# A change to a kernel

A Trainium2 kernel in raw Bass. Each change is traced through the code before it is run; then its result is given, and at the end why.

## The inputs

From the reference program:

~~~python
D_MODEL = 2048
BATCH = 1
SEQ = 256
DEPTH = 2
SSM_WIDTH = D_MODEL // 2
SSM_GROUP = 16
SSM_GROUPS = SSM_WIDTH // SSM_GROUP
SSM_STATE = 64
ATTN_WIDTH = D_MODEL - SSM_WIDTH
HEAD_DIM = 64
ATTN_HEADS = ATTN_WIDTH // (2 * HEAD_DIM)
MIX_WIDTH = SSM_WIDTH + ATTN_WIDTH
IN_WIDTH = 2 * SSM_WIDTH + 4 * ATTN_WIDTH
ROPE_THETA = 10000.0
Q_BLOCK = 128
NORM_EPS = 1e-6
DT_MIN = 1e-3
DT_MAX = 1e-1
DEPTH_2 = 1
CHUNK = 64
PLE_DIM = 256
RW_HEADS = 16
RW_HEAD_DIM = 64
RW_WIDTH = RW_HEADS * RW_HEAD_DIM
RW_DECAY_LORA = 64
RW_A_LORA = 64
RW_GATE_LORA = 160
RW_GN_EPS = 64e-5
RW_COLS = 3 * RW_WIDTH + RW_DECAY_LORA + RW_A_LORA + RW_GATE_LORA
RW_SPLITS = (RW_WIDTH, 2 * RW_WIDTH, 3 * RW_WIDTH, 3 * RW_WIDTH + RW_DECAY_LORA, 3 * RW_WIDTH + RW_DECAY_LORA + RW_A_LORA)
MLA_HEADS = 8
MLA_Q_RANK = 512
MLA_KV_RANK = 512
MLA_NOPE = 128
MLA_ROPE = 64
MLA_V = 128
MLA_COLS = MLA_Q_RANK + MLA_KV_RANK + MLA_ROPE
ROPE_BASE = 10000.0
GATE_COLS = 2 * D_MODEL
D_FF = 5632
def setup_inputs(seed=0):
    out = dict(first_inputs(seed))
    for name, value in second_inputs(seed + 1).items():
        if name != "x":
            out[name + "_2"] = value
    return out
def setup_inputs(seed=0):
    import zlib
    import numpy as np
    out = dict(_drawn_inputs(seed))
    spreads = {}
    factors = {'norm_g': 6.398,
     'ssm_a_re': 64.0,
     'ssm_a_im': 58.544,
     'ssm_b_re': 64.0,
     'ssm_b_im': 64.0,
     'ssm_c_re': 64.0,
     'ssm_c_im': 64.0,
     'ssm_log_step': 64.0,
     'b_glu': 8.0,
     'lam_q1': 3.916,
     'lam_k1': 8.0,
     'lam_q2': 8.0,
     'sub_g': 8.0,
     'rw_w2_2': 28.853,
     'rw_lnx_w_2': 32.752,
     'rw_lnx_b_2': 34.368,
     'mla_q_norm_2': 8.0,
     'mla_kv_norm_2': 8.0,
     'post_mix_norm_2': 3.713,
     'pre_ffn_norm_2': 3.775,
     'conv_b_2': 3.839,
     'post_ffn_norm_2': 18.195,
     'ple_norm_2': 23.62,
     'rw_k_k_2': 3.755,
     'rw_k_a_2': 2.902,
     'rw_r_k_2': 2.995}
    for name, (base, spread) in spreads.items():
        noise = np.random.default_rng([zlib.crc32(name.encode()), seed]).standard_normal(out[name].shape)
        drawn = base * np.exp(spread * noise) if base else spread * noise
        out[name] = __import__('jax').numpy.asarray(drawn.astype(out[name].dtype))
    for name, factor in factors.items():
        out[name] = (out[name] * factor).astype(out[name].dtype)
    return out
~~~

## The kernel

This version passes the check below. Parts that the changes do not touch are left out, as marked.

~~~python
import math
from contextlib import ExitStack
import numpy as np
import concourse.bass as bass
from concourse import mybir
F32 = mybir.dt.float32
FR = mybir.dt.float32r
I32 = mybir.dt.int32
ALU = mybir.AluOpType
ACT = mybir.ActivationFunctionType
AX = mybir.AxisListType.X
MUL, ADD, SUB, MAX, MIN = ALU.mult, ALU.add, ALU.subtract, ALU.max, ALU.min
# ... lines 13 to 17 left out
]
PCOL = {}
NPAR = 0
for _n, _c in PARAMS:
    PCOL[_n] = NPAR
# ... lines 23 to 30 stand in the diff
NCON = 0
for _n, _c in CONSTS:
    CCOL[_n] = NCON
    NCON += _c
LAM_INIT = [0.8 - 0.6 * math.exp(-0.3 * l) for l in range(2)]
EXPMH = math.exp(-0.5)
GELU_C = math.sqrt(2.0 / math.pi)
def const_array():
    p = np.arange(128)
    s, t = p[:, None], p[None, :]
    c = np.zeros((128, NCON), np.float32)
    def put(name, a):
        n = dict(CONSTS)[name]
        c[:, CCOL[name]:CCOL[name] + n] = np.asarray(a, np.float32).reshape(128, -1) if np.ndim(a) else a
    put("ident", np.eye(128))
# ... lines 46 to 48 left out
            rot[m + 32, m] = -1
        else:
            rot[m - 32, m] = 1
    put("rot", rot)
    put("ones", 1.0)
# ... lines 54 to 67 stand in the diff
    put("ph1", np.where(top, 0.25, 0))
    put("ph2", np.where(top, 0.5, 0.25))
    put("ph1r", np.where(top, math.pi / 2, 0))
    put("ph2r", np.where(top, math.pi, math.pi / 2))
    put("hpi", math.pi / 2)
    put("eps", 1e-6)
    put("gneps", 64e-5)
    put("kk9", np.broadcast_to(np.arange(9), (128, 9)))
    put("c8", np.broadcast_to(np.arange(32) * 8, (128, 32)))
    put("quad", p[:, None] % 32 == np.arange(3)[None, :])
    put("nsgn", np.where(top, -1, 1))
    put("cm", np.broadcast_to(np.arange(32) > 0, (128, 32)))
# ... lines 80 to 82 left out
NS = 4
HALF = 1024
# ... lines 85 to 87 left out
class Cursor:
    def __init__(self, at):
        self.at = at
    def alloc(self, n):
        assert not self.at < N1 < self.at + n
        self.at += n
        assert self.at <= N1 + N2, self.at
        return self.at - n
_c = Cursor(0)
RING = _c.alloc(NR * UNIT)
# ... lines 98 to 103 stand in the diff
GP = _c.alloc(16)
RS = _c.alloc(256)
RS2 = _c.alloc(256)
LAM = _c.alloc(4)
CA = _c.alloc(16)
TMP = _c.alloc(1024)
BASE = _c.at
ACC = _c.alloc(1024)
IM, R8, ARE, AIM, STP, RE, TH, T1, T2, CO, SI, EM1 = (_c.alloc(64) for _ in range(12))
P1, P2, PK = (_c.alloc(576) for _ in range(3))
BC0, GS = _c.alloc(512), _c.alloc(256)
CC1, VV, VX1, WI1, TM, KS = (_c.alloc(n) for n in (576, 512, 512, 512, 576, 240))
CAZ = _c.alloc(547)
CT1 = _c.alloc(512)
ZZ, ZY = _c.alloc(256), _c.alloc(256)
WI2 = _c.alloc(512)
APR = _c.alloc(768)
APT, ASM, ANM, ASS, AMH = ACC + 512, ACC + 896, ACC + 904, ACC + 912, ACC + 916
_c = Cursor(N1)
UT, U8, QT, KT, VT_ = (_c.alloc(2048) for _ in range(5))
GB, FREE = _c.alloc(512), _c.alloc(512)
QR, QI, NCOL = _c.alloc(64), _c.alloc(64), _c.alloc(4)
KB, VB, PQ = VT_, VT_ + 512, VT_ + 1024
XT, YT, SN = CON + CCOL["spare"], SI, QR
GPM = CA
RSH = CON + CCOL["spare"]
SETS = ((CC1, VX1, WI1, CT1, CT1 + 128, CT1 + 256, CT1 + 384), (PK, FREE, WI2, ARE, ARE + 128, ARE + 256, ARE + 384))
_c = Cursor(BASE)
AR, BK, Y, G = (_c.alloc(n) for n in (4096, 4096, 2048, 2048))
KPE, KPZ, LO, GD, GD2 = (_c.alloc(256) for _ in range(5))
PL, OMM, OKA, W0H = (_c.alloc(n) for n in (64, 27, 8, 16))
TMPS = _c.at
DD, OO, MBT, DT, MRK, EE, D2, D2T = (_c.alloc(n) for n in (512, 512, 768, 512, 512, 512, 512, 512))
Q0T, QTT, BTM = (_c.alloc(n) for n in (768, 768, 1024))
KTT, KE, VTK = (_c.alloc(256) for _ in range(3))
KNR, VR, CQR = _c.alloc(32), _c.alloc(32), _c.alloc(4)
_c = Cursor(TMPS)
LD, CU, AA, KK, RT1, RT2 = (_c.alloc(256) for _ in range(6))
LW = DT
STS = (DD, OO)
QN, QP, KN, VV2 = AR, AR + 2048, BK, BK + 2048
SQK = D2
SQY = (MBT, DT, D2, D2T)
CQ, CQH = Q0T, BTM + 768
MPR, MPT, MSM, MNM = TMPS + 1024, TMPS + 1408, TMPS + 1792, TMPS + 1800
GT = TMPS
MO = AR
_c = Cursor(BASE)
FO, FT, EM, PP = (_c.alloc(n) for n in (4096, 1536, 4096, 512))
FH = NF
SQF = N1 + 5632 + 6 * 256
def mix_tile(n):
    return (Y if n < 8 else G - 2048) + 256 * n
class Mem:
    def __init__(self, nc, ctx):
        self.ar = ctx.enter_context(nc.sbuf_tensor("arena", [128, N1], F32))
        self.fr = ctx.enter_context(nc.sbuf_tensor("rounded", [128, NF], FR))
        with nc.sbuf_tensor("upper", [128, N2], F32) as up:
# ... lines 162 to 164 left out
        self.scr_u = nc.dram_tensor("scr_u", (2, 1024, 256), F32).ap()
        self.scr_y = nc.dram_tensor("scr_y", (2, 1024, 256), F32).ap()
        self.scr_g = nc.dram_tensor("scr_g", (56, 128, 256), F32).ap()
        self.scr_k = nc.dram_tensor("scr_k", (2, 128, 240), F32).ap()
        self.scr_z = nc.dram_tensor("scr_z", (2, 16, 128, 256), F32).ap()
    @staticmethod
    def steps(dims):
        ap, step = [], 1
        for d in reversed(dims):
            if isinstance(d, tuple):
                ap.append([d[0], d[1]])
            else:
                ap.append([step, d])
                step *= d
        return ap[::-1]
    def V(self, off, *dims, p0=0, np_=128):
        t, n, o = (self.ar, N1, off) if off < N1 else (self.up, N2, off - N1)
        return bass.AP(tensor=t, offset=p0 * n + o, ap=[[n, np_]] + self.steps(dims))
    def R(self, off, *dims, np_=128):
        t, n, o = (self.fr, NF, off) if off < NF else (self.upr, N2, off - NF)
        return bass.AP(tensor=t, offset=o, ap=[[n, np_]] + self.steps(dims))
    def B(self, bank, off, *dims, p0=0, np_=128):
        return bass.AP(tensor=self.ps, offset=p0 * 4096 + bank * 512 + off, ap=[[4096, np_]] + self.steps(dims))
    def par(self, name, j=0, np_=128, p0=0):
        return self.V(PAR + PCOL[name] + j, 1, np_=np_, p0=p0)
# ... lines 190 to 196 stand in the diff
        return self.R(HS + 1024 * g, 1024), self.R(HS + 4096 + 1024 * g, 1024)
    def up_tile(self, at, j):
        return self.R(NF + at - N1 + 256 * j, 256)
    def FP(self, k):
# ... lines 201 to 203 left out
PHASES = {"u": 1, "z": 3, "rope": 3, "v": 3, "ga": 1, "gb": 4, "xa": 1, "xo": 3, "xf": 3, "rw": 3, "kpe": 3, "cq": 3, "gate": 2,
          "qn": 1, "qp": 3, "kn": 1, "v2": 3, "brw": 1, "bmla": 3, "mo": 2, "up0": 4, "up1": 5, "e": 1, "d0": 1,
          "d1": 3, "pg": 4}
BANK_FREE = {"u": "ev_act", "z": "ev_dve", "rope": "ev_dve", "v": "ev_act2", "ga": "ev_act", "gb": "ev_act",
             "xa": "ev_dve", "xo": "ev_dve", "xf": "ev_dve", "rw": "ev_rs", "kpe": "ev_dve", "cq": "ev_rs", "gate": "ev_rs", "qn": "ev_act",
             "qp": "ev_dve", "kn": "ev_act", "v2": "ev_act2", "brw": "ev_dve", "bmla": "ev_dve", "mo": "ev_act",
             "up0": "ev_rs", "up1": "ev_rs", "e": "ev_act", "d0": "ev_act", "d1": "ev_dve", "pg": "ev_act"}
TAKES = {"z": (0,), "rope": (0,), "v": (0,), "xo": (1,), "xf": (0, 1), "rw": (0,), "kpe": (0,), "cq": (0, 1), "gate": (0,), "qp": (0,),
         "v2": (0,), "mo": (0,), "up0": (0,), "up1": (0,), "d1": (1,), "pg": (0, 2)}
GIVES = {"z": {2: (0, "sl")}, "rope": {2: (0, "ropes")}, "v": {1: (0, "ev_pe")}, "xo": {2: (1, "sum_dve")},
         "xf": {2: (0, "sum_pool"), 3: (1, "sum_pool")}, "rw": {2: (0, "ev_dve")},
         "kpe": {2: (0, "ropes")}, "cq": {2: (1, "sum_dve"), 3: (0, "sl")}, "gate": {1: (0, "sl")},
         "qp": {2: (0, "ropes")}, "v2": {1: (0, "ev_pe")}, "mo": {2: (0, "sum_dve")}, "up0": {2: (0, "ev_dve")}, "up1": {2: (0, "ev_dve")}, "d1": {2: (1, "sum_dve")},
         "pg": {1: (0, "em_dve"), 3: (2, "sum_dve")}}
def kind_of(name, n):
# ... lines 219 to 230 left out
    return {"w_outa": "xa", "w_outm": "xo", "w_brw": "brw", "w_bmla": "bmla", "w_out2": "mo", "w_ple": "e", "w_pg": "pg",
# ... lines 232 to 247 left out
        self.o, self.name, self.l, self.n, self.bank, self.before = o, name, l, n, bank, before
        self.kind = "xf" if (name, l) == ("w_outm", 1) else kind_of(name, n)
        self.slots = {}
class Timeline:
# ... lines 252 to 282 left out
        self.items, at = [], 0
# ... lines 284 to 292 left out
        self.place, self.before, user = [], [], [-1] * 8
# ... lines 294 to 340 left out
        before, self.bank_user[b] = self.bank_user.get(b), user
# ... lines 342 to 371 left out
    def follow(self, bank=None):
# ... lines 373 to 484 left out
        for half in range(2):
# ... lines 486 to 514 left out
        for half in range(2):
# ... lines 516 to 627 left out
    def run(self):
# ... lines 629 to 697 left out
        gf, gk = self.final(), self.keys()
# ... lines 699 to 703 left out
        self.drain(gf, gk)
# ... lines 705 to 734 left out
        def rows(g):
            for k in range(4 * g, 4 * g + 4):
                self.add("hf", k)
            if g < 3:
                self.scaled("mo", g + 1)
# ... lines 740 to 784 left out
    def then_inc(self, sem, *keys):
        p = self.port
        p.signals.count(sem, 1, p.name, *keys)
        p.n[sem] = p.n.get(sem, 0) + 1
        self.told = sem, p.n[sem]
        if self.ins is not None:
            self.ins.then_inc(p.signals.sems[sem], 1)
# ... lines 792 to 796 left out
    def wait_ge(self, sem, key):
        if self.e is not None:
            self.wait_value(sem, self.signals.value[sem, key])
# ... lines 800 to 803 left out
    def settle(self):
        if self.newest.told is None:
            self.newest.then_inc(self.name + "_step")
        if self.e is not None:
            self.wait_value(*self.newest.told)
    def put(self, ins):
        self.newest = Op(self, ins)
        return self.newest
# ... lines 812 to 815 left out
    def tt(self, o, a, b, op):
        return self.put(self.e and self.e.tensor_tensor(o, a, b, op))
# ... lines 818 to 822 left out
        return self.put(self.e and self.e.scalar_tensor_tensor(out=o, in0=a, scalar=s, in1=b, op0=o1, op1=o2))
# ... lines 824 to 833 left out
    def act(self, o, a, f, bias=None, scale=1.0, accum=None):
        kw = {} if accum is None else {"accum_out": accum}
        if f != ACT.Copy:
            kw["bias"] = self.m.con("zero", np_=o.ap[0][1], p0=o.offset // o.ap[0][0]) if bias is None else bias
        return self.put(self.e and self.e.activation(o, a, f, scale=scale, **kw))
    def mm(self, o, l, r, start, stop):
        return self.put(self.e and self.e.matmul(o, l, r, start=start, stop=stop, skip_group_check=True))
# ... lines 841 to 880 left out
def parted(m, tag, j):
# ... lines 882 to 892 left out
    src, to = (UT, U8) if tag[0] == "ys" else (QT, KT)
    return (m.up_tile(to, j), m.up_tile(src, j)), src + 256 * j, (tag[0], tag[1], j)
U4 = [(hd, hf) for hd in range(2) for hf in range(2)]
def tensor_program(pe, m, tl, D):
    V, R, B, con = m.V, m.R, m.B, m.con
    def mm(t, k, p, b8):
        if k == 0:
            bank_ready(pe, tl, t.before)
        (r1, r2), key = moving(m, t.name, t.l, k)
        pe.wait_ge("rhs", key)
        pe.wait_ge("w_hi", p)
        M = 32 if (t.name, t.n) == ("w_in2", 26) else 128
        off = p % NS * 2 * HALF + b8 * 128
        o = B(t.bank, 0, 256, np_=M)
        pe.mm(o, R(off, M), r1, k == 0, False)
        pe.mm(o, R(off, M), r2, False, False)
        pe.wait_ge("w_lo", p)
        x = pe.mm(o, R(off + HALF, M), r1, False, k == t.nk - 1)
        told = [("out", t.o)] * (k == t.nk - 1) + [("half", p)] * (b8 == 7)
        if told:
            x.then_inc("mm", *told)
# ... lines 914 to 963 left out
    def rmsf():
        pe.wait_ge("sum_dve", ("hf", 3))
        pe.wait_ge("x_dve", ("mo", 3))
# ... lines 967 to 971 left out
        for i, at in enumerate((RS, RS2)):
# ... lines 973 to 995 left out
    def s5_run(l, b, i):
# ... lines 997 to 1012 left out
        if i == 2:
            pe.wait_ge("s5_act", ("xt", l, b))
            pe.tr(B(3, 256, 128), V(XT, 128))
            for h in range(2):
                x = pe.mm(B(3, 384, 128, p0=64 * h, np_=64), V(XT + 64 - 64 * h, 64), con("ident"), True, True)
            x.then_inc("s5_pe", ("xs", l, b))
        if i == 4:
            pe.wait_ge("s5_wi", (l, b, 3))
            pe.wait_ge("s5_dve", ("sn", l, b))
            for g in range(4):
                pe.mm(B(3, 128, 128, p0=32 * g, np_=32), u(g), V(WI + g * 128, 128), True, False)
            for g in range(4):
                x = pe.mm(B(3, 128, 128, p0=32 * g, np_=32), V(SN + g * 32, 32), V(CC + g * 144 + 16, 128), False, True)
# ... lines 1026 to 1029 left out
    def att(l, h, i):
        q, k = QT + 256 * h, KB + 256 * (h % 2)
        if i == 0:
# ... lines 1033 to 1037 left out
            for mp, bank in ((0, 5), (1, 6)):
                if h or l:
                    pe.wait_ge(("att_act", "att_dve")[mp], (("yn", "y")[mp],) + ((l, h - 1) if h else (0, 7)))
                for qb in range(2):
                    nk = 128 * (qb + 1)
                    x = pe.mm(B(bank, 128 * qb, nk), V(q + 128 * qb, 128, p0=64 * mp, np_=64),
                              V(k, nk, p0=64 * mp, np_=64), True, True)
# ... lines 1045 to 1057 left out
        if i == 13:
            pe.wait_ge("att_act", ("yn", l, h))
            for qb in range(2):
                x = pe.tr(B(6, 128 * qb, 128), V(APR + 128 * qb, 128))
            x.then_inc("att_pe", ("yt", l, h))
# ... lines 1063 to 1083 stand in the diff
            pe.mm(B(3, 0, 256), V(LW, 128, np_=64), V(LO, 256, np_=64), True, True)
            pe.mm(B(4, 0, 256), V(LW, 128, p0=64, np_=64), V(LO, 256, p0=64, np_=64), True, True).then_inc("rw_pe", ("d", i))
            over(6, 0, KNR + 2 * i).then_inc("rw_pe", ("kk", i))
            pe.wait_ge("rw_dve", "gd")
            pe.mm(B(5, 0, 256), V(LW + 128, 128), V(GD, 256), True, False)
            pe.mm(B(5, 0, 256), V(LW + 256, 128, np_=32), V(GD2, 256, np_=32), False, True).then_inc("rw_pe", ("g", i))
        if s == 3:
            pe.wait_ge("rw_act", ("ld", i))
            pe.wait_ge("rw_dve", ("rk", i))
# ... lines 1093 to 1106 stand in the diff
                bank_ready(pe, tl, tl.bank7)
            for hf in range(2):
                pe.tr(B(7, 128 * hf, 128), V(Af + 128 * hf, 128))
            for hf in range(2):
                x = pe.tr(B(7, 256 + 128 * hf, 128), V(Bf + 128 * hf, 128))
# ... lines 1112 to 1120 stand in the diff
            for hf in range(2):
                x = pe.tr(B(7, 256 + 128 * hf, 128), V(Vf + 128 * hf, 128))
            x.then_inc("rw_pe", ("tkv", i))
        if s == 6:
            pe.wait_ge("rw_dve", ("mrk", i))
            four(3, DT, DD).then_inc("rw_pe", ("s1", i))
            four(4, DD, DT).then_inc("rw_pe", ("s2", i))
        if s == 7:
            pe.wait_ge("rw_act", ("d2t", i))
            four(5, D2T, EE).then_inc("rw_pe", ("e1", i))
            four(3, D2T, D2).then_inc("rw_pe", ("s3", i))
            four(4, D2, D2T).then_inc("rw_pe", ("s4", i))
        if s == 8:
            pe.wait_ge("rw_act", ("d4t", i))
            pe.wait_ge("rw_dve", ("e1", i))
            four(5, DT, EE).then_inc("rw_pe", ("e2", i))
            four(4, DD, DT).then_inc("rw_pe", ("s5", i))
        if s == 9:
            pe.wait_ge("rw_act", ("d8t", i))
            pe.wait_ge("rw_dve", ("e2", i))
# ... lines 1141 to 1173 stand in the diff
        pe.wait_ge("rw_dve", ("st", c - 1))
        if c < 7:
            for i in range(8):
                for hd, p in enumerate(rows):
                    x = pe.mm(B(3 + hd, 64 * i, 64, **p), V(BK + 512 * i + 64 * c, 64, **p), V(before + 64 * i, 64, **p), True, True)
            x.then_inc("rw_pe", ("tf", c))
        pe.wait_ge("rw_dve", ("ys", c - 1))
        for i in range(8):
            for hd, p in enumerate(rows):
                x = pe.mm(B(5 + hd, 32 * i, 32, **p), V(before + 64 * i, 64, **p), V(G + 256 * i + 32 * c, 32, **p), True, True)
        x.then_inc("rw_pe", ("ty", c))
    def heads(bank, at, squares):
        for th in range(2):
            x = pe.mm(B(bank, at + 16 * th, 2), V(squares + 128 * th, 128), V(CON + CCOL["blk"], (64, 2)), True, True)
        return x
    def over(bank, at, columns):
        for th in range(2):
            for hd in range(2):
                x = pe.mm(B(bank, at + 128 * th, 128, p0=64 * hd, np_=64), V(columns + 16 * th + hd, (0, 64)), con("ident"), True, True)
        return x
    def kk(i):
        pe.wait_ge("s5_act", ("ks", 1, 15))
        pe.wait_ge("rw_act", ("ksq", i))
        heads(4, 2 * i, SQK + 256 * i).then_inc("rw_pe", ("ksq", i))
    def rw_post(i, s):
        if s == 0:
# ... lines 1200 to 1202 left out
            for h in range(2):
                x = pe.mm(B(3 + i % 2, 256 * h, 256), con("blk"), V(Y + 512 * i + 256 * h, 256), True, True)
            x.then_inc("rw_pe", ("mean", i))
        if s == 1:
            pe.wait_ge("rw_act", ("sq", i))
# ... lines 1208 to 1217 left out
    def cq_norm(s):
        if s == 0:
            for n in range(8):
                pe.wait_ge("sum_dve", ("ev", tl.out_of["w_in2", 0, 28 + n].o))
            pe.wait_ge("rw_act", ("y", 2))
            for a, at in enumerate((RS, RS2)):
# ... lines 1224 to 1274 left out
def scalar_program(act, m, tl, D):
    V, R, B, con, par = m.V, m.R, m.B, m.con, m.par
    def begin():
# ... lines 1278 to 1282 left out
        act.wait_ge("mod_dve", "zero")
# ... lines 1284 to 1286 left out
    def hi(p):
        item, src = half_at(tl, p)
        act.wait_ge(f"ring{tl.place[item]}", item)
        if p >= NS:
            act.wait_ge("mm", ("half", p - NS))
        act.act(R(p % NS * 2 * HALF, HALF), V(src, HALF), ACT.Copy).then_inc("w_hi", p)
    row = [None]
    def modrow(l, j, u, bank):
# ... lines 1295 to 1298 left out
        act.act(V(ACC, 512), B(bank, 0, 512), ACT.Copy).then_inc("mod_act", ("row", (l, j)))
# ... lines 1300 to 1313 left out
        act.act(V(RSH, 256), B(3, 0, 256), ACT.Sqrt, bias=V(LAM, 1), scale=1.0 / 2048)
        act.act(V(RS, 256), B(3, 256, 256), ACT.Sqrt, bias=con("eps"), scale=1.0 / 2048).then_inc("norm_act", ("sqrt", "h2"))
# ... lines 1316 to 1321 left out
    def hf(k):
        act.wait_ge("x_dve", ("mo", k // 4))
# ... lines 1324 to 1329 left out
        act.act(V(RS, 256), B(3, 0, 256), ACT.Sqrt, bias=con("eps"), scale=1.0 / 2048).then_inc("norm_act", ("sqrt", "hf"))
# ... lines 1331 to 1344 left out
    def part(tag, j):
        to, src, key = parted(m, tag, j)
# ... lines 1347 to 1364 left out
        act.act(to[0], V(src, 256), ACT.Copy).then_inc("part_act", key)
    def s5_setup(l, i, part):
        if part:
            return
        if i == 0:
            act.wait_ge("l_s5", l)
            act.act(V(STP, 64), V(STP, 64), ACT.Exp).then_inc("s5_act", ("step", l))
# ... lines 1372 to 1393 left out
    def s5_sine(l, p):
# ... lines 1395 to 1398 left out
        act.act(both(ARE + 256), both(ARE + 256), ACT.Sin, scale=con("sgn")).then_inc("s5_act", ("ph", l, p))
    def s5_run(l, b, i):
        for at, pe_key, to, src, key in ((1, "x", XT, 0, "xt"), (5, "y", YT, 128, "yt"), (7, "yu", U8 + 128 * b, 0, "y")):
            if i == at:
                act.wait_ge("s5_pe", (pe_key, l, b))
                act.act(V(to, 128), B(3, src, 128), ACT.Copy).then_inc("s5_act", (key, l, b))
# ... lines 1405 to 1435 left out
    def rw_first():
        act.wait_ge("ev_dve", ("ev", tl.out_of["w_in2", 0, 26].o))
        act.act(V(LO, 256, np_=64), V(LO, 256, np_=64), ACT.Tanh)
        act.act(V(GD, 256), V(GD, 256), ACT.Tanh, scale=0.5)
        act.act(V(GD2, 256, np_=32), V(GD2, 256, np_=32), ACT.Tanh, scale=0.5).then_inc("rw_act", "lora")
    def kk(i):
        act.wait_ge("ev_dve", ("ev", tl.out_of["w_in2", 0, 8 + i].o))
        act.act(V(SQK + 256 * i, 256), V(rw_place(8 + i), 256), ACT.Square, scale=par("k_k", i)).then_inc("rw_act", ("ksq", i))
    def kkn():
        act.wait_ge("rw_pe", ("ksq", 7))
        act.act(V(KNR, 32), B(4, 0, 32), ACT.Sqrt).then_inc("rw_act", "kn")
    bonus = {}
    def rw(i, s, slot):
        if s == 1:
            act.wait_ge("rw_pe", ("d", i))
            act.act(V(LD, 256), B(3, 0, 256), ACT.Tanh, bias=V(W0H + i, 1), scale=0.5)
            act.act(V(AA, 256), B(4, 0, 256), ACT.Tanh, bias=V(W0H + 8 + i, 1), scale=0.5).then_inc("rw_act", ("ld", i))
        if s == 3:
            bonus[i] = V(TMP + 256 * slot[0], 256)
            act.wait_ge("rw_dve", ("ld2", i))
            act.act(V(RT1, 256), V(CU, 256), ACT.Exp)
            act.act(V(RT2, 256), V(CU, 256), ACT.Exp, scale=-1.0)
            act.act(V(LD, 256), V(LD, 256), ACT.Exp).then_inc("rw_act", ("ex", i))
        if s == 4:
# ... lines 1460 to 1493 stand in the diff
            act.act(V(SQY[i], 512), V(Y + 512 * i, 512), ACT.Square).then_inc("rw_act", ("sq", i))
    def rw_std():
        act.wait_ge("rw_pe", ("var", 3))
        act.act(V(VR, 32), B(5, 0, 32), ACT.Sqrt, bias=con("gneps"), scale=1.0 / 64).then_inc("rw_act", "std")
# ... lines 1498 to 1517 left out
    def square(t, src, sem):
        act.wait_ge(sem, ("ev", t.o))
        s = tile_ready(act, t.slots[max(t.slots)])
        act.act(V(s, 256), V(src, 256), ACT.Square).then_inc("sq_act", ("ev", t.o))
    def ev(t, ph):
        n, b, l, key = t.n, t.bank, t.l, ("ev", t.o)
# ... lines 1524 to 1538 left out
        elif t.kind in ("v", "v2") and ph == 2:
            hd = (n - 8) // 4
            if t.kind == "v" and hd >= 2:
                act.wait_ge("att_pe", ("o", l, hd - 2))
            o = V(VB + 256 * (hd % 2), 2, 128) if t.kind == "v" else V(VV2 + 128 * (n - 8), (1024, 2), (1, 128))
# ... lines 1544 to 1590 left out
        elif t.kind in ("up0", "up1"):
            j, part = n // 2, n % 2
            if ph == 1:
                act.wait_ge("ev_rs", key)
                if j:
                    act.wait_ge("f_dve", ("gf"[part], j - 1))
# ... lines 1597 to 1627 left out
def vector_program(dve, m, tl, D):
    V, R, B, con, par = m.V, m.R, m.B, m.con, m.par
# ... lines 1630 to 1660 left out
    def low(dst, src, key):
        dve.wait_ge("part_act", key)
        hi, lo = dst
        dve.tt(lo, src, hi.bitcast(F32), SUB).then_inc("rhs", key)
    def begin():
        dve.memset(V(LAM, 1), 0.0).then_inc("mod_dve", "zero")
# ... lines 1667 to 1675 left out
    def lo(p):
        item, src = half_at(tl, p)
        dve.wait_ge("w_hi", p)
        off = p % NS * 2 * HALF
        dve.tt(R(off + HALF, HALF), V(src, HALF), R(off, HALF).bitcast(F32), SUB).then_inc("w_lo", p)
    def modend(l, j, bank, group):
        dve.wait_ge("mod_pe", ("col", (l, j)))
        at = 48 * l + 4 * (j - group + 1)
# ... lines 1684 to 1700 left out
        dve.tt(V(QT, 2, np_=64), V(PAR + PCOL["lam"], 2, np_=64), V(PAR + PCOL["lam"] + 2, 2, np_=64), MUL)
# ... lines 1702 to 1710 left out
    def tables(which, i):
# ... lines 1712 to 1718 left out
        sin_arg(V(COS, 256), V(t + 256, 256), V(t + 512, 256), 0.25, con("hpi")).then_inc("table_dve", (which, 0))
        sin_arg(V(SIN, 256), V(t + 256, 256), V(t + 512, 256), 0.0, con("zero")).then_inc("table_dve", (which, 1))
# ... lines 1721 to 1752 left out
    def part(tag, j):
        to, src, key = parted(m, tag, j)
        low(to, V(src, 256), key)
    def s5_setup(l, i, part):
        if i == 1 and part == 0:
            dve.wait_ge("s5_act", ("step", l))
# ... lines 1759 to 1761 left out
        if i == 1 and part == 1:
            dve.settle()
            dve.tt(V(TM, 64, 9), V(IM, (1, 64), (0, 9)), V(CON + CCOL["kk9"], (0, 64), (1, 9)), MUL)
            dve.tt(V(PK, 64, 9), V(RE, (1, 64), (0, 9)), V(CON + CCOL["kk9"], (0, 64), (1, 9)), MUL).then_inc("s5_dve", ("arg", l))
# ... lines 1766 to 1778 left out
        if i == 3 and part == 3:
            bounded(V(P1, 576), con("ph1r")).then_inc("s5_dve", ("p", l, 0))
# ... lines 1781 to 1784 left out
        if i == 4 and part == 2:
            bounded(V(P2, 576), con("ph2r")).then_inc("s5_dve", ("p", l, 1))
        if i == 5 and part == 0:
            sin_arg(V(CO, 64), V(IM, 64), V(T1, 64), 0.25, con("hpi")).then_inc("s5_dve", ("trig", l, 0))
        if i == 5 and part == 1:
            sin_arg(V(SI, 64), V(IM, 64), V(T1, 64), 0.0, con("zero")).then_inc("s5_dve", ("trig", l, 1))
# ... lines 1791 to 1865 left out
    def s5_phase(l, p):
# ... lines 1867 to 1869 left out
        chunks = lambda name: V(CON + CCOL[name], (0, 2), (0, 4), (1, 32))
# ... lines 1871 to 1912 left out
    def att(l, h, i):
        if i == 1:
            for mp in range(2):
                dve.wait_ge("att_pe", ("s", l, h, mp))
            dve.tt(V(APR, (384, 2), (256, 2), (1, 128)), B(5, 0, (512, 2), (256, 2), (1, 128)),
                   V(CON + CCOL["caus"], (0, 2), (0, 2), (1, 128)), ADD)
# ... lines 1919 to 1949 left out
        dve.memset(V(KPZ, 256, np_=64), 0.0).then_inc("rw_dve", "init")
    def rw_first():
        dve.wait_ge("rw_act", "lora")
        dve.ts(V(GD, 256), V(GD, 256), 0.5, 0.5, MUL, ADD)
        dve.ts(V(GD2, 256, np_=32), V(GD2, 256, np_=32), 0.5, 0.5, MUL, ADD).then_inc("rw_dve", "gd")
    def kkn():
        dve.wait_ge("rw_act", "kn")
        dve.ts(V(KNR, 32), V(KNR, 32), 1e-12, None, MAX)
        dve.settle()
        dve.recip(V(KNR, 32), V(KNR, 32)).then_inc("rw_dve", "kr")
# ... lines 1960 to 1967 stand in the diff
            dve.settle()
            dve.scan(V(CU, 256), con("scm"), V(LD, 256))
            dve.ts(V(AA, 256), V(AA, 256), 0.5, 0.5, MUL, ADD).then_inc("rw_dve", ("aa", i))
            t = tile_ready(dve, slot)
            dve.wait_ge("rw_pe", ("g", i))
            dve.copy(V(t, 256), B(5, 0, 256)).then_inc("rw_dve", ("gs", i))
        if s == 2:
            dve.wait_ge("rw_pe", ("kk", i))
            dve.stt(V(KK, 256), V(Kf, 256), par("k_k", i), B(6, 0, 256), MUL, MUL)
# ... lines 1977 to 1979 left out
            dve.tt(V(Kf, 256), V(Kf, 256), V(RT2, 256), MUL)
            dve.settle()
            dve.stt(V(D2, 256), V(Rf, 256), par("r_k", i), V(Kf, 256), MUL, MUL).then_inc("rw_dve", ("rk", i))
            dve.tt(V(LD, 256), V(CU, 256), V(LD, 256), SUB).then_inc("rw_dve", ("ld2", i))
        if s == 3:
# ... lines 1985 to 1987 left out
            dve.wait_ge("rw_act", ("ex", i))
            dve.tt(V(Rf, 256), V(Rf, 256), V(RT1, 256), MUL)
            dve.copy(V(PL + 8 * i, 8), V(RT1 + 31, (32, 8)))
            dve.stt(V(Af, 256), V(KK, 256), -1.0, V(LD, 256), MUL, MUL)
            dve.tt(V(Kf, 256), V(Kf, 256), V(RT2, 256), MUL)
            dve.tt(V(KK, 256), V(KK, 256), V(AA, 256), MUL)
            dve.settle()
# ... lines 1995 to 2035 stand in the diff
            dve.wait_ge("rw_act", ("y", 7))
            dve.wait_ge("rw_dve", ("af", 7))
            dve.copy(V(STS[0], 8, 64), V(AR, (512, 8), (1, 64))).then_inc("rw_dve", ("st", 0), ("ys", 0))
        rows = [dict(p0=64 * hd, np_=64) for hd in range(2)]
        if c < 7:
            dve.wait_ge("rw_pe", ("tf", c))
            for hd, p in enumerate(rows):
                dve.tt(V(D2, 8, 64, **p), B(3 + hd, 0, 8, 64, **p), V(PL + c, (8, 8), (0, 64), **p), MUL)
            dve.settle()
            dve.tt(V(after, 8, 64), V(D2, 8, 64), V(AR + 64 * c, (512, 8), (1, 64)), ADD).then_inc("rw_dve", ("st", c))
        dve.wait_ge("rw_pe", ("ty", c))
        for hd, p in enumerate(rows):
            y = V(Y + 32 * c, (256, 8), (1, 32), **p)
            x = dve.tt(y, y, B(5 + hd, 0, 8, 32, **p), ADD)
        x.then_inc("rw_dve", ("ys", c))
    def rw_post(i, s):
        y = V(Y + 512 * i, 512)
# ... lines 2053 to 2055 left out
        if s == 2:
# ... lines 2057 to 2061 left out
            for h in range(2):
                yh = V(Y + 512 * i + 256 * h, 256)
# ... lines 2064 to 2067 left out
    def rw_std():
        dve.wait_ge("rw_act", "std")
# ... lines 2070 to 2074 left out
    def cq(k):
        g, src = k // 4, V(CQ + 256 * k, 256)
        dve.wait_ge("mla_act", "cqb")
        dve.wait_ge(f"l_cq{g}", g)
        dve.stt(src, src, V(PAR + PCOL[("q_norm", "kv_norm")[g]] + k % 4, 1), V((RS, RS2)[g], 256), MUL,
# ... lines 2080 to 2105 left out
    def scale(tag, g):
        src, stream, sem = {"mo": (MO, "w_out2", "ev_act"), "fo": (FO, "w_down1", "g_act"), "em": (EM, "w_pg", "g_act")}[tag]
# ... lines 2108 to 2111 left out
    def post(tag, g):
        src, x = {"mo": MO, "fo": FO, "em": EM}[tag], V(X + 1024 * g, 1024)
        dve.wait_ge("norm_dve", ("scaled", tag, g))
        dve.tt(x, x, V(src + 1024 * g, 1024), ADD).then_inc("x_dve", (tag, g))
# ... lines 2116 to 2124 left out
    def ev(t, ph):
# ... lines 2126 to 2138 left out
        elif t.kind in ("rope", "qp", "kpe") and ph == 2:
            if t.kind == "rope":
                hd = (n - 8) // 4
                o = V(KB + 256 * (hd % 2) if (n - 8) % 4 else QT + 256 * hd, 256)
                if (n - 8) % 4 and hd >= 2:
                    dve.wait_ge("att_pe", ("s", l, hd - 2, 1))
# ... lines 2145 to 2152 left out
            if t.kind == "kpe":
# ... lines 2154 to 2156 left out
                dve.memset(V(KPE, 256, p0=64, np_=64), 0.0).then_inc("kpe_dve", 0)
# ... lines 2158 to 2256 left out
def gpsimd_program(pool, m, tl, D):
    V = m.V
# ... lines 2259 to 2261 left out
    def begin():
        pool.dma(V(QT + 8, 256).bitcast(I32), D["pos1"], "l_pos", 1)
        pool.memset(V(AMH, 2), -0.5).then_inc("att_pool", "half")
        pool.wait_ge("att_pool", "half")
# ... lines 2266 to 2277 left out
    def s5_prep(l, b, i):
# ... lines 2279 to 2287 left out
        if i == 8:
            pool.wait_ge("s5_taps", (l, b))
            for g in range(4):
                rows = bass.AP(tensor=m.scr_k.tensor, offset=m.scr_k.offset + (128 * (b % 2) + 32 * g) * 240,
                               ap=[[16, 8], [240, 16], [1, 128]])
                pool.dma(V(WI + 128 * g, 128), rows, "s5_wi", (l, b, g))
    def s5_y(l, half):
        pool.wait_ge("s5_act", ("y", l, 8 * half + 7))
# ... lines 2296 to 2299 left out
    def s5_yr(l, half):
        pool.wait_ge(f"s5_y8{half}", (l, 7))
        src = m.scr_y[l, 512 * half:512 * half + 512].rearrange("(j p) t -> p j t", p=128)
# ... lines 2303 to 2320 left out
    def rw(i, s, slot):
        if s in (1, 3):
            pool.wait_ge("rw_dve" if s == 1 else "rw_act", ("gs" if s == 1 else "bo", i))
# ... lines 2324 to 2332 left out
        for place, at, sem in ((b, 40, f"l_bo{i % 2}"), (g, 32, f"l_gg{i % 2}")):
# ... lines 2334 to 2400 left out
def sync_program(sp, m, tl, D, out):
    V = m.V
# ... lines 2403 to 2415 left out
    def s5_u8(l, half):
        for j in range(4 * half, 4 * half + 4):
            sp.wait_ge(f"u{j}", l)
        for q in range(8):
            src = bass.AP(tensor=m.scr_u.tensor, offset=m.scr_u.offset + l * 262144 + half * 131072 + (7 - q) * 32,
# ... lines 2421 to 2478 left out
def arrange(i):
# ... lines 2480 to 2488 left out
    src = {
# ... lines 2490 to 2554 left out
~~~

## The check

Each version is built for the chip and then run in the instruction-level simulator with its race detector on. The run must end, and the outputs must be finite and agree with the reference within bounds. A version can fail by a data race, a semaphore race, a deadlock, NaN or inf, wrong values, a read of memory that it has not written, or a refusal by the build. The simulator fills memory that was never written with NaN and refuses most reads of bytes that still belong to an earlier tile.

## Change 1, to the kernel above

~~~diff
--- before.py
+++ after.py
@@ -23,8 +23,8 @@
     NPAR += _c
 CONSTS = [
     ("ident", 128), ("rot", 128), ("ones", 128), ("blk", 128), ("spare", 128), ("caus", 128), ("chk", 128),
-    ("m16s", 128), ("mo", 128), ("m32i", 128), ("m16t", 128), ("m32t", 128), ("scm", 256), ("id64", 64),
-    ("ch4", 4), ("invf", 1), ("sgn", 1), ("ph1", 1), ("ph2", 1), ("ph1r", 1), ("ph2r", 1), ("hpi", 1), ("zero", 1),
+    ("m16s", 32), ("mo", 32), ("m32i", 32), ("m16t", 32), ("m32t", 32), ("i32", 32), ("scm", 256), ("id64", 64),
+    ("invf", 1), ("sgn", 1), ("ph1", 1), ("ph2", 1), ("ph1r", 1), ("ph2r", 1), ("hpi", 1), ("zero", 1),
     ("eps", 1), ("gneps", 1), ("kk9", 9), ("c8", 32), ("cm", 32), ("nsgn", 1), ("quad", 3),
 ]
 CCOL = {}
@@ -54,14 +54,15 @@
     put("blk", s // 64 == t // 64)
     put("caus", np.where(t <= s, 0, -1e30))
     put("chk", np.where(t // 64 <= s // 64, 0, -1e30))
-    put("m16s", (s < t) & (s // 16 == t // 16))
-    put("mo", (s < t) & (s // 32 == t // 32) & (s // 16 != t // 16))
-    put("m32i", (s <= t) & (s // 32 == t // 32))
-    put("m16t", (t < s) & (s // 16 == t // 16))
-    put("m32t", (t < s) & (s // 32 == t // 32))
+    i, j = s % 32, np.arange(32)[None, :]
+    put("m16s", (i < j) & (i // 16 == j // 16))
+    put("mo", (i < j) & (i // 16 != j // 16))
+    put("m32i", i <= j)
+    put("m16t", (j < i) & (i // 16 == j // 16))
+    put("m32t", j < i)
+    put("i32", i == j)
     put("scm", np.broadcast_to(np.arange(256) % 32 != 0, (128, 256)))
     put("id64", p[:, None] % 64 == np.arange(64)[None, :])
-    put("ch4", p[:, None] // 32 == np.arange(4)[None, :])
     put("invf", np.float32(10000.0) ** (-(p % 32).astype(np.float32) / np.float32(32)))
     top = p < 64
     put("sgn", np.where(top, 1, -1))
@@ -98,6 +99,7 @@
 X = _c.alloc(4096)
 PAR = _c.alloc(NPAR)
 CON = _c.alloc(NCON)
+ROOM = _c.alloc(452)
 COS = _c.alloc(256)
 SIN = _c.alloc(256)
 MODC = _c.alloc(96)
@@ -190,7 +192,7 @@
     def con(self, name, n=None, j=0, np_=128, p0=0):
         return self.V(CON + CCOL[name] + j, n or dict(CONSTS)[name], np_=np_, p0=p0)
     def mask4(self, name):
-        return self.V(CON + CCOL[name], (0, 4), (1, 128))
+        return self.V(CON + CCOL[name], (0, 4), (1, 32))
     def HT(self, j):
         return self.R(HS + 256 * j, 256), self.R(HS + 4096 + 256 * j, 256)
     def HT4(self, g):
@@ -1063,21 +1065,38 @@
     def rw(i, s, slot):
         Rf, Kf, Vf = AR + 512 * i + 256, BK + 512 * i + 256, Y + 256 * i
         Af, Bf = AR + 512 * i, BK + 512 * i
-        def half(base, hd, hf, *dims):
-            return V(base + 128 * hf, *dims, p0=64 * hd, np_=64)
-        def four(bank, l, r, n=128):
-            for u in range(4):
-                x = pe.mm(B(bank, 128 * u, n), V(l + 128 * u, 128), V(r + 128 * u, n), True, True)
+        def chunks():
+            return [(u, dict(p0=32 * r, np_=32)) for u in range(4) for r in range(4)]
+        def scores(bank, l, r, *dims):
+            for hf in range(2):
+                for c in range(4):
+                    for hd in range(2):
+                        at = 128 * hf + 32 * c
+                        x = pe.mm(B(bank + hd, 128 * hf, 32 * (1 if len(dims) == 1 else 2), p0=32 * c, np_=32),
+                                  V(l + at, 32, p0=64 * hd, np_=64), V(r + at, *dims, p0=64 * hd, np_=64), True, True)
             return x
-        def apply(bank, l, src):
-            for u in range(4):
-                x = pe.mm(B(bank, 256 * u, 192), V(l + 128 * u, 128), V(src + 192 * u, 192), True, True)
+        def four(bank, l, r):
+            for u, p in chunks():
+                x = pe.mm(B(bank, 32 * u, 32, **p), V(l + 32 * u, 32, **p), V(r + 32 * u, 32, **p), True, True)
+            return x
+        def apply(bank, l, step, src):
+            for u, p in chunks():
+                x = pe.mm(B(bank, 128 * u, 96, **p), V(l + step * u, 32, **p), V(src + 96 * u, 96, **p), True, True)
+            return x
+        def rows(at, n, l, step, r, step_r):
+            for hf in range(2):
+                for c in range(4):
+                    for hd in range(2):
+                        u, p = 2 * hd + hf, dict(p0=32 * c, np_=32)
+                        x = pe.mm(B(3 + c, at + 128 * hf, n, p0=64 * hd, np_=64), V(l + step * u, 64, **p),
+                                  V(r + step_r * u, n, **p), True, True)
             return x
         if s == 0:
             pe.wait_ge("l_lw", i)
             pe.wait_ge("rw_act", "lora")
             if i:
                 pe.wait_ge("rw_dve", ("af", i - 1))
+                pe.wait_ge("rw_act", ("y", i - 1))
             else:
                 pe.wait_ge("norm_act", ("sqrt", "h2"))
             pe.wait_ge("rw_dve", "kr")
@@ -1093,14 +1112,9 @@
             pe.mm(B(4, 0, 256), con("blk"), V(D2, 256), True, True).then_inc("rw_pe", ("rk", i))
         if s == 4:
             pe.wait_ge("rw_dve", ("z", i))
-            for u, (hd, hf) in enumerate(U4):
-                x = pe.mm(B(3 + hd, 256 * hf, 256), half(Bf, hd, hf, 128), half(Af, hd, hf, (256, 2), (1, 128)), True, True)
-            x.then_inc("rw_pe", ("ab", i))
-            for u, (hd, hf) in enumerate(U4):
-                x = pe.mm(B(5 + hd, 256 * hf, 256), half(Af, hd, hf, 128), half(Bf, hd, hf, (256, 2), (1, 128)), True, True)
-            x.then_inc("rw_pe", ("ba", i))
+            scores(3, Bf, Af, (256, 2), (1, 32)).then_inc("rw_pe", ("ab", i))
+            scores(5, Af, Bf, (256, 2), (1, 32)).then_inc("rw_pe", ("ba", i))
             if i:
-                pe.wait_ge("rw_act", ("y", i - 1))
                 if i == 3:
                     pe.wait_ge("mla_act", "cqb")
             else:
@@ -1112,9 +1126,7 @@
             x.then_inc("rw_pe", ("tab", i))
         if s == 5:
             pe.wait_ge("rw_dve", ("m3", i))
-            for u, (hd, hf) in enumerate(U4):
-                x = pe.mm(B(3 + hd, 256 * hf, 128), half(Kf, hd, hf, 128), half(Rf, hd, hf, 128), True, True)
-            x.then_inc("rw_pe", ("mrk", i))
+            scores(3, Kf, Rf, 32).then_inc("rw_pe", ("mrk", i))
             pe.wait_ge("rw_act", ("bt", i))
             for hf in range(2):
                 pe.tr(B(7, 128 * hf, 128), V(Kf + 128 * hf, 128))
@@ -1141,33 +1153,22 @@
             four(5, D2T, EE).then_inc("rw_pe", ("e3", i))
         if s == 10:
             pe.wait_ge("rw_dve", ("e3", i))
-            apply(3, EE, Q0T).then_inc("rw_pe", ("a1", i))
+            apply(3, EE, 32, Q0T).then_inc("rw_pe", ("a1", i))
         if s == 11:
             pe.wait_ge("rw_act", ("a1", i))
-            apply(5, OO, QTT).then_inc("rw_pe", ("a2", i))
+            apply(5, OO, 32, QTT).then_inc("rw_pe", ("a2", i))
         if s == 12:
             pe.wait_ge("rw_act", ("a2", i))
-            apply(3, EE, Q0T).then_inc("rw_pe", ("a3", i))
+            apply(3, EE, 32, Q0T).then_inc("rw_pe", ("a3", i))
         if s == 13:
             pe.wait_ge("rw_dve", ("a3", i))
             pe.wait_ge("rw_act", ("kv", i))
-            for u, (hd, hf) in enumerate(U4):
-                x = pe.mm(B(7, 128 * hf, 128, p0=64 * hd, np_=64), V(QTT + 192 * u, 64), V(MBT + 192 * u, 128), True, True)
-            x.then_inc("rw_pe", ("g7", i))
-            for u in range(4):
-                x = pe.mm(B(4 + u // 2, 256 * (u % 2), 192), V(QTT + 192 * u + 64, 128), V(MBT + 192 * u, 192), True, True)
-            x.then_inc("rw_pe", ("hk", i))
-            for u, (hd, hf) in enumerate(U4):
-                x = pe.mm(B(3, 256 * hf, 256, p0=64 * hd, np_=64), V(QTT + 192 * u, 64), V(BTM + 256 * u, 256), True, True)
-            x.then_inc("rw_pe", ("f", i))
+            apply(7, QTT + 64, 96, MBT).then_inc("rw_pe", ("hk", i))
+            rows(0, 96, QTT, 96, MBT, 96).then_inc("rw_pe", ("gf", i))
         if s == 14:
             pe.wait_ge("rw_dve", ("vm", i))
-            for u, (hd, hf) in enumerate(U4):
-                x = pe.mm(B(6, 256 * hf, 256, p0=64 * hd, np_=64), V(KE + 64 * u, 64), V(BTM + 256 * u, 256), True, True)
-            x.then_inc("rw_pe", ("e", i))
-            for u, (hd, hf) in enumerate(U4):
-                x = pe.mm(B(7, 128 * hf, 128, p0=64 * hd, np_=64), V(VTK + 64 * u, 64), V(MRK + 128 * u, 128), True, True)
-            x.then_inc("rw_pe", ("y", i))
+            rows(0, 64, KE, 64, VTK, 64).then_inc("rw_pe", ("e", i))
+            rows(256, 32, VTK, 64, MRK, 32).then_inc("rw_pe", ("y", i))
     def rw_seq(c):
         rows = [dict(p0=64 * hd, np_=64) for hd in range(2)]
         before = STS[(c - 1) % 2]
@@ -1460,34 +1461,34 @@
             act.wait_ge("rw_dve", ("bo", i))
             act.act(bonus[i], bonus[i], ACT.Identity, bias=par("lnx_b", i)).then_inc("rw_act", ("bo", i))
             act.wait_ge("rw_pe", ("tab", i))
-            act.act(V(Q0T, (384, 2), (192, 2), (1, 64)), B(7, 0, (64, 2), (128, 2), (1, 64)), ACT.Copy)
-            act.act(V(MBT + 128, (384, 2), (192, 2), (1, 64)), B(7, 256, (64, 2), (128, 2), (1, 64)), ACT.Copy).then_inc("rw_act", ("bt", i))
+            act.act(V(Q0T, (192, 2), (96, 2), (1, 64)), B(7, 0, (64, 2), (128, 2), (1, 64)), ACT.Copy)
+            act.act(V(MBT + 32, (192, 2), (96, 2), (1, 64)), B(7, 256, (64, 2), (128, 2), (1, 64)), ACT.Copy).then_inc("rw_act", ("bt", i))
         if s == 5:
             act.wait_ge("rw_pe", ("tkv", i))
             act.act(V(KTT, (128, 2), (64, 2), (1, 64)), B(7, 0, (64, 2), (128, 2), (1, 64)), ACT.Copy)
             act.act(V(VTK, (128, 2), (64, 2), (1, 64)), B(7, 256, (64, 2), (128, 2), (1, 64)), ACT.Copy).then_inc("rw_act", ("kv", i))
         if s == 6:
             act.wait_ge("rw_pe", ("s1", i))
-            act.act(V(D2, 512), B(3, 0, 512), ACT.Copy)
+            act.act(V(D2, 128), B(3, 0, 128), ACT.Copy)
             act.wait_ge("rw_pe", ("s2", i))
-            act.act(V(D2T, 512), B(4, 0, 512), ACT.Copy).then_inc("rw_act", ("d2t", i))
+            act.act(V(D2T, 128), B(4, 0, 128), ACT.Copy).then_inc("rw_act", ("d2t", i))
         if s == 7:
             act.wait_ge("rw_pe", ("s3", i))
-            act.act(V(DD, 512), B(3, 0, 512), ACT.Copy)
+            act.act(V(DD, 128), B(3, 0, 128), ACT.Copy)
             act.wait_ge("rw_pe", ("s4", i))
-            act.act(V(DT, 512), B(4, 0, 512), ACT.Copy).then_inc("rw_act", ("d4t", i))
+            act.act(V(DT, 128), B(4, 0, 128), ACT.Copy).then_inc("rw_act", ("d4t", i))
         if s == 8:
             act.wait_ge("rw_pe", ("s5", i))
-            act.act(V(D2T, 512), B(4, 0, 512), ACT.Copy).then_inc("rw_act", ("d8t", i))
+            act.act(V(D2T, 128), B(4, 0, 128), ACT.Copy).then_inc("rw_act", ("d8t", i))
         if s == 10:
             act.wait_ge("rw_pe", ("a1", i))
-            act.act(V(QTT, 4, 192), B(3, 0, (256, 4), (1, 192)), ACT.Copy).then_inc("rw_act", ("a1", i))
+            act.act(V(QTT, 4, 96), B(3, 0, (128, 4), (1, 96)), ACT.Copy).then_inc("rw_act", ("a1", i))
         if s == 11:
             act.wait_ge("rw_pe", ("a2", i))
-            act.act(V(Q0T, 4, 192), B(5, 0, (256, 4), (1, 192)), ACT.Copy).then_inc("rw_act", ("a2", i))
+            act.act(V(Q0T, 4, 96), B(5, 0, (128, 4), (1, 96)), ACT.Copy).then_inc("rw_act", ("a2", i))
         if s == 14:
             act.wait_ge("rw_pe", ("y", i))
-            act.act(V(Y + 256 * i, 256), B(7, 0, 256), ACT.Copy).then_inc("rw_act", ("y", i))
+            act.act(V(Y + 256 * i, 2, 4, 32), B(3, 256, (128, 2), (512, 4), (1, 32)), ACT.Copy).then_inc("rw_act", ("y", i))
     def rw_post(i, s):
         if s == 0:
             act.wait_ge("rw_dve", ("sq", i))
@@ -1960,8 +1961,9 @@
     def rw(i, s, slot):
         Rf, Kf, Vf = AR + 512 * i + 256, BK + 512 * i + 256, Y + 256 * i
         Af, Bf = AR + 512 * i, BK + 512 * i
-        quad = lambda bank, off: B(bank, off, (256, 4), (1, 128))
-        f4 = lambda base: V(base, 4, 128)
+        quad = lambda bank, off: B(bank, off, (512, 2), (128, 2), (1, 32))
+        f4 = lambda base, step=32: V(base, (2 * step, 2), (step, 2), (1, 32))
+        mask = lambda name: V(CON + CCOL[name], (0, 2), (0, 2), (1, 32))
         if s == 1:
             dve.wait_ge("rw_act", ("ld", i))
             dve.ts(V(LD, 256), V(LD, 256), -0.5 * EXPMH, -0.5 * EXPMH, MUL, ADD)
@@ -1995,41 +1997,35 @@
             dve.tt(V(Bf, 256), V(KK, 256), V(RT2, 256), MUL).then_inc("rw_dve", ("z", i))
         if s == 4:
             dve.wait_ge("rw_pe", ("ab", i))
-            dve.tt(f4(DD), quad(3, 0), m.mask4("m16s"), MUL)
-            dve.tt(f4(OO), quad(3, 0), m.mask4("mo"), MUL)
-            dve.tt(V(MBT, (192, 4), (1, 128)), quad(3, 128), m.mask4("m32i"), MUL).then_inc("rw_dve", ("m3", i))
+            dve.tt(f4(DD), quad(3, 0), mask("m16s"), MUL)
+            dve.tt(f4(OO), quad(3, 0), mask("mo"), MUL)
+            dve.tt(f4(MBT, 96), quad(3, 32), mask("m32i"), MUL).then_inc("rw_dve", ("m3", i))
             dve.wait_ge("rw_pe", ("ba", i))
-            dve.tt(f4(DT), quad(5, 0), m.mask4("m16t"), MUL)
-            dve.tt(V(Q0T + 64, (192, 4), (1, 128)), quad(5, 128), m.mask4("m32t"), MUL)
-            dve.settle()
-            dve.tt(f4(EE), f4(DD), m.mask4("ident"), ADD).then_inc("rw_dve", ("ee", i))
+            dve.tt(f4(DT), quad(5, 0), mask("m16t"), MUL)
+            dve.tt(f4(Q0T + 64, 96), quad(5, 32), mask("m32t"), MUL)
+            dve.tt(V(EE, 4, 32), V(DD, 4, 32), m.mask4("i32"), ADD).then_inc("rw_dve", ("ee", i))
         if s == 5:
             dve.wait_ge("rw_pe", ("mrk", i))
-            dve.tt(f4(MRK), quad(3, 0), m.mask4("m32i"), MUL).then_inc("rw_dve", ("mrk", i))
-            dve.wait_ge("rw_act", ("bt", i))
-            dve.tt(V(BTM, (256, 4), (64, 4), (1, 64)), V(MBT + 128, (192, 4), (0, 4), (1, 64)),
-                   V(CON + CCOL["ch4"], (0, 4), (1, 4), (0, 64)), MUL)
+            dve.tt(f4(MRK), quad(3, 0), mask("m32i"), MUL).then_inc("rw_dve", ("mrk", i))
         if s in (7, 8, 9):
             e = f"e{s - 6}"
             dve.wait_ge("rw_pe", (e, i))
-            dve.tt(V(EE, 512), V(EE, 512), B(5, 0, 512), ADD).then_inc("rw_dve", (e, i))
+            dve.tt(V(EE, 128), V(EE, 128), B(5, 0, 128), ADD).then_inc("rw_dve", (e, i))
         if s == 12:
             dve.wait_ge("rw_pe", ("a3", i))
-            dve.tt(V(QTT, 4, 192), V(QTT, 4, 192), B(3, 0, (256, 4), (1, 192)), ADD).then_inc("rw_dve", ("a3", i))
+            dve.tt(V(QTT, 4, 96), V(QTT, 4, 96), B(3, 0, (128, 4), (1, 96)), ADD).then_inc("rw_dve", ("a3", i))
         if s == 13:
-            dve.wait_ge("rw_pe", ("g7", i))
-            dve.tt(V(G + 256 * i, 256), B(7, 0, 256), V(Rf, 256), ADD)
             dve.wait_ge("rw_pe", ("hk", i))
-            dve.tt(f4(MRK), f4(MRK), quad(4, 0), ADD)
-            dve.wait_ge("rw_pe", ("f", i))
-            dve.tt(V(Bf, 8, 64), B(3, 0, 8, 64), V(CON + CCOL["id64"], (0, 8), (1, 64)), ADD)
+            dve.tt(V(MRK, 4, 32), V(MRK, 4, 32), B(7, 0, (128, 4), (1, 32)), ADD)
             dve.wait_ge("rw_act", ("kv", i))
-            dve.tt(V(KE, 4, 64), V(KTT, 4, 64), B(4, 128, (256, 4), (1, 64)), ADD)
-            dve.tt(V(BTM, (256, 4), (64, 4), (1, 64)), V(VTK, (64, 4), (0, 4), (1, 64)),
-                   V(CON + CCOL["ch4"], (0, 4), (1, 4), (0, 64)), MUL).then_inc("rw_dve", ("vm", i))
+            dve.tt(V(KE, 4, 64), V(KTT, 4, 64), B(7, 32, (128, 4), (1, 64)), ADD)
+            dve.wait_ge("rw_pe", ("gf", i))
+            dve.tt(V(G + 256 * i, 2, 4, 32), B(3, 0, (128, 2), (512, 4), (1, 32)), V(Rf, 2, 4, 32), ADD)
+            dve.tt(V(Bf, 2, 4, 64), B(3, 32, (128, 2), (512, 4), (1, 64)), V(CON + CCOL["id64"], (0, 2), (0, 4), (1, 64)),
+                   ADD).then_inc("rw_dve", ("vm", i))
         if s == 14:
             dve.wait_ge("rw_pe", ("e", i))
-            dve.tt(V(Af, 8, 64), B(6, 0, 8, 64), V(PL + 8 * i, (1, 8), (0, 64)), MUL).then_inc("rw_dve", ("af", i))
+            dve.tt(V(Af, 2, 4, 64), B(3, 0, (128, 2), (512, 4), (1, 64)), V(PL + 8 * i, (4, 2), (1, 4), (0, 64)), MUL).then_inc("rw_dve", ("af", i))
     def rw_seq(c):
         after = STS[c % 2]
         if c == 1:
~~~

### Trace

1. The hunks in order:
 - CONSTS: five 128-column masks become 32 columns, `i32` is added, `ch4` is removed.
 - `const_array`: the masks are rebuilt on `i, j` within 32.
 - `ROOM = _c.alloc(452)` is added.
 - `mask4` takes 32 columns.
 - Tensor `rw`: the new helpers `scores` and `rows` and the rewritten `four` and `apply` use 32-row blocks (`scores` only for its outputs). The ACT `y` wait moves from step 4 to step 0. Steps 4, 5, 10 to 14 change. Banks 3 to 7; signals `g7` and `f` are replaced by `gf`.
 - Scalar `rw`: copies become 128 or 96 wide, and `y` is read from banks 3 to 6.
 - Vector `rw`: views `quad`, `f4`, `mask`; a `settle` and the BTM writes are removed; steps 13 and 14 are remapped.

2. Space and constants. Removed columns: 5·128 + 4 = 644. Added: 6·32 = 192. The difference, 452, is exactly `ROOM`, so every later offset stays. `put("i32", i == j)` fills the new name before any read, and `ch4` has no remaining printed use. This closes.

3. Does `scores` match `quad`? For hd=0, hf=0, c=0 the stationary operand is Bf columns 0..31 on partitions 0..63. The moving operand is `(256, 2), (1, 32)`, that is Af and Rf columns, N=64. The output is bank 3, columns 0..63, partitions 0..31. A middle trip, hd=1, hf=0, c=2, goes to bank 4, partitions 64..95. The last, hd=1, hf=1, c=3, goes to bank 4, columns 128..191, partitions 96..127. `quad(3, 0)` walks (512,2),(128,2), so u = 2·hd + hf, and offset 32 gives the R part. With `dims` equal to `32`, N is 32. All partitions and columns read have been written.

4. Layout of the solve. Q0T is 96 per u: `A` transposed in 0..63 and `m32t` in 64..95. MBT holds `m32i` in 0..31 and `B` transposed in 32..95. `apply` ends at column 128·3+96 = 480 of one bank. The `hk` result at 0..31 feeds MRK and at 32..95 feeds KE. `rows(0, 96, QTT, 96, MBT, 96)` writes bank 3+c at 128·hf: 0..31 goes to G, 32..95 to Bf. The read `(128, 2), (512, 4)` walks hf, then c. The indices agree, and so does `PL + 8 * i, (4, 2), (1, 4)`. Values close.

5. Are the PE tiles legal? `four` and `apply` use 32 rows at 32r and output at 32r; `rows` uses 32 rows at 32c and output at 64·hd. The Trainium skill, on packing small matmuls (TensorE), allows tile positions 0/32/64/96. In `four` and `apply`, different row tiles write one bank in different quadrants. The PSUM page quotes a ban per bank, but its measured error concerns one bank × quadrant. That leaves a doubt here, not a finding. `rows` and `scores` avoid the question by giving each row tile its own bank.

6. Moved and removed waits. Step 0 now waits `("y", i - 1)` on ACT before it rewrites banks 3 to 6, which is needed because `y` now lives there. Trip i=0 skips it, trips 1 to 7 wait on the previous trip's last step, and no cycle appears. Bank 7 at step 4 was last read by DVE for KE, before `vm`, in trips 1 to 7 except trip 3, where step 4 waits for `cqb`; PE waited on `vm` before issuing the `y` matmuls, so step 0's wait covers that DVE read. Step 13's `apply(7, ...)` waits `("kv", i)`, after the ACT reads of bank 7. Its successor `rows` writes banks 3 to 6, while DVE reads only bank 7 for `hk`. This closes.

7. Removed `settle` in vector step 4. The lines are `dve.tt(f4(DD), quad(3, 0), mask("m16s"), MUL)` and later `dve.tt(V(EE, 4, 32), V(DD, 4, 32), m.mask4("i32"), ADD)`. Does any wait order that write of DD before this read? Between them stand OO, MBT with `m3`, a wait on `("ba", i)`, DT and Q0T. PE issues `ba` straight after `ab`, without waiting for `m3`, so that wait says nothing about DD. The VectorE page says a same-engine read-after-write is not made safe by the drain, though one intervening op was measured to remove the stale read. Four ops intervene, so a stale value is unlikely on the chip; a detector that orders same-engine accesses only by semaphores would report it. This stays a possible race.

8. Step 14 on PE:
 `rows(0, 64, KE, 64, VTK, 64).then_inc("rw_pe", ("e", i))`
 `rows(256, 32, VTK, 64, MRK, 32).then_inc("rw_pe", ("y", i))`
 Each call makes 16 matmuls. The first writes columns 0..63 and 128..191 of banks 3, 4, 5, 6 on all partitions. The second writes columns 256..287 and 384..415 of the same banks and partitions. Bytes do not overlap. No wait stands between the calls.

9. Who reads meanwhile? DVE does `dve.wait_ge("rw_pe", ("e", i))` and reads `B(3, 0, (128, 2), (512, 4), (1, 64))`, banks 3 to 6, all quadrants. From the moment `e` rises, PE is issuing the 16 `y` matmuls into those banks. Does anything hold PE until `af`? Only `pe.wait_ge("rw_dve", ("af", i - 1))` in step 0 of the next trip, which comes after the `y` matmuls. So the PE write and the DVE read of one bank × quadrant are unordered. The Trainium skill's PSUM page says such a pair collides even on disjoint columns, and that guarding must be by bank × quadrant, not address.

10. A second pair: ACT waits `("y", i)` and reads `B(3, 256, (128, 2), (512, 4), (1, 32))`, banks 3 to 6, while DVE may still be reading `e` there. Nothing in step 14 makes ACT wait for `af`. The same page counts reads by two engines as a collision too. The replaced code put `e` in bank 6 and `y` in bank 7, so neither pair existed. It happens on every trip, from i=0.

11. Remaining places. Step 5's `mrk` goes to banks 3 and 4 after `m3`, which follows DVE's reads of them; the transposes then use bank 7. Steps 6 to 12 use separate banks per signal, with a wait before reuse. They close.

12. Weighing. Values, layout and space agree, and no deadlock is seen. The firm fault is the bank sharing of `e` and `y` in step 14, with no order between PE and DVE or between DVE and ACT. The missing `settle` before EE is met earlier in time but is less certain; it is a race of the same class. The forecast is a data race, most likely reported as a PSUM bank conflict. The remaining chance of passing rests on a detector that compares bytes only and trusts DVE order.

Verdict before the run: it fails with a data race (chance of passing: 17 in 100).

### Result

The version failed with a data race.

~~~text
RaceCondition: Single-core race (core 0)
READ(upper) without proper synchronization with prior op WRITE(upper) which is DVE instruction #1842, but this READ is only synchronized with DVE instructions through #1838.
Prior Instruction I-36969 : DVE TensorTensor wait:S[s_rw_pe]>=13 out=[dt.float32@upper_set+3443:[[11400, 128], [1, 128]]] in=[dt.float32@acc_set+1536:[[4096, 128], [512, 2], [128, 2], [1, 32]], dt.float32@arena_set+11877:[[25348, 128], [0, 2], [0, 2], [1, 32]]] op=AluOpType.mult 
Current Instruction I-36975 : DVE TensorTensor out=[dt.float32@upper_set+6259:[[11400, 128], [1, 128]]] in=[dt.float32@upper_set+3443:[[11400, 128], [1, 128]], dt.float32@arena_set+12037:[[25348, 128], [0, 4], [1, 32]]] op=AluOpType.add  update:S[s_rw_dve]++1
~~~

## Trying a fix

Step 7 found it: I-36969 (DVE #1842) writes DD at upper+3443 under `m16s`; I-36975 reads it for EE under `i32` (12037 = 11877 + 5·32), synchronized only through #1838. The settle must return. Steps 9 and 10's bank sharing, another fault, gets a DVE wait on `y`.

~~~diff
--- before.py
+++ after.py
@@ -2004,4 +2004,5 @@
             dve.tt(f4(DT), quad(5, 0), mask("m16t"), MUL)
             dve.tt(f4(Q0T + 64, 96), quad(5, 32), mask("m32t"), MUL)
+            dve.settle()
             dve.tt(V(EE, 4, 32), V(DD, 4, 32), m.mask4("i32"), ADD).then_inc("rw_dve", ("ee", i))
         if s == 5:
@@ -2026,4 +2027,5 @@
         if s == 14:
             dve.wait_ge("rw_pe", ("e", i))
+            dve.wait_ge("rw_act", ("y", i))
             dve.tt(V(Af, 2, 4, 64), B(3, 0, (128, 2), (512, 4), (1, 64)), V(PL + 8 * i, (4, 2), (1, 4), (0, 64)), MUL).then_inc("rw_dve", ("af", i))
     def rw_seq(c):
~~~

The settle waits for the Q0T write, the newest op before EE, and so for DD. In step 14 DVE now reads banks 3 to 6 after PE's `y` matmuls and ACT's copy. ACT's `y` waits only for PE, which waits for `vm` and not `af`, so no cycle shows in the printed lines. No space changes. A later race or a wrong value, hidden because the run stopped at EE, remains the main risk. Chance of passing: 83 in 100.

The patched version passed the check.

The run confirms that the patched version passes the check; it was not run on a chip. The settle cures the fault, though it waits for Q0T, newer than DD; a wait on `m3` would be narrower. No run tested the two edits apart. The step 14 wait orders the bank sharing that the trace found, and gives up DVE's read of `e` beside the `y` matmuls and ACT's copy.

## Why change 1 failed

The message supplies the rule for DVE: queue order on the engine does not order a read after a write. Before the change `dve.settle()` protected the EE add. The wait on `ba` cannot replace it, since PE issues `ba` straight after `ab`, without waiting for anything that DVE does in step 4.

On a chip, harm is unlikely. In the cases the VectorE page measured, one intervening op removed the stale read, and four stand here. That is a measurement, not a guarantee.

The trace in hindsight. The forecast was right, but its ranking was wrong: step 7 had the reported pair, with the right four intervening ops, and step 12 placed it second.

Step 7 is not false but too weak in "stays a possible race", and step 12 is false in "most likely reported as a PSUM bank conflict": the checker reports the DD read itself.

Step 1 is false in "copies become 128 or 96 wide": the `bt` copies keep inner runs of 64.

The bank sharing of steps 8 to 10 is real by the PSUM page, but the failing run stopped earlier, so no run shows whether the checker would report it. The patched version keeps `e` and `y` in banks 3 to 6 and orders DVE's read after ACT's copy of `y`. The row-tile doubt of step 5 stays open for the chip.

When a change removes a same-engine `settle` between a write and a later read, find a remaining wait ahead of the read whose increment comes from that write or a later compute instruction of that engine, directly or through other engines, or an explicit drain between the two; other intervening instructions on the queue do not satisfy this race detector.
